# Hybrid four-branch attention layer with gating, merge and output projection

A Trainium2 kernel in Tile, and a series of changes to it. Each change is traced through the code, then its result is given.

The layer is a list of `units`, each one slab of weights. `emit_load` brings a slab into a `raw` slot, `emit_split` cuts it into a high part (`whi`, ScalarE) and a remainder (`wlo`, VectorE), TensorE multiplies it into a `pm` PSUM tile, and a post function reads that tile out. The loop over `units` loads three units ahead and splits `AHEAD` units ahead, and in each iteration `run_background` steps generators that hold the attention and normalization work before the unit's own matmuls are issued. The body runs under `tc.manual_schedule()`, so the order in which this loop issues work arranges the engines. Pools `ppool`, `p1` and `p2` are opened and closed in turn, and tiles of one tag share its slots.

## The inputs

The reference program's inputs, by name, type and shape:

~~~text
x_prompt: float32 [1, 256, 2048]
x_sample: float32 [1, 64, 2048]
cache_sb_k: float32 [1, 1, 128, 8, 64]
cache_sb_v: float32 [1, 1, 128, 8, 64]
cache_band_k: float32 [1, 1, 128, 8, 64]
cache_band_v: float32 [1, 1, 128, 8, 64]
cache_diff_k: float32 [1, 1, 128, 4, 2, 64]
cache_diff_v: float32 [1, 1, 128, 4, 128]
cache_mla_ckv: float32 [1, 1, 128, 128]
cache_mla_krope: float32 [1, 1, 128, 32]
norm_pre: float32 [1, 2048]
norm_post: float32 [1, 2048]
w_in: float32 [1, 2048, 15392]
band_bias: float32 [1, 513, 8]
t5_table: float32 [32, 4]
diff_lambda: float32 [1, 4, 64]
diff_subln: float32 [1, 128]
mla_q_norm: float32 [1, 384]
mla_w_q_up: float32 [1, 384, 768]
mla_kv_norm: float32 [1, 128]
mla_w_kv_up: float32 [1, 128, 1024]
w_branch: float32 [1, 4, 512, 2048]
w_out: float32 [1, 2048, 2048]
~~~

## The kernel

This version passes the check below. Parts that the changes do not touch are left out, as marked.

~~~python
import math
from contextlib import ExitStack
import numpy as np
import concourse.bass as bass
import concourse.tile as tile
from concourse import mybir
from concourse._compat import with_exitstack
F32 = mybir.dt.float32
F32R = mybir.dt.float32r
AF = mybir.ActivationFunctionType
OP = mybir.AluOpType
AX = mybir.AxisListType
D = 2048
KC = D // 128
SP = 256
SS = 64
T = SP + SS
PAST = 128
EPS = 1e-6
NEG = -1e30
DIN = 15392
COL_A, COL_B, COL_C, COL_D, COL_G, COL_M = 0, 1536, 3072, 4608, 5152, 7200
MLA_SCALE = 96.0 ** -0.5
LAM_INIT = 0.8 - 0.6 * math.exp(-0.0)
NCP = 128
C_TRI, C_MD, C_MS, C_CS, C_OH = 0, 128, 256, 384, 704
NCE = 1088
def make_consts():
# ... lines 29 to 48 left out
    ce[bucket, C_OH + np.arange(384)] = 1.0
    return cp, ce
@with_exitstack
def hybrid_streaming_kernel(ctx, tc, ins, outs):
    nc = tc.nc
    ctx.enter_context(tc.manual_schedule())
    PSUM = bass.MemoryType.PSUM
    def flat(ap, spec):
        return ap.rearrange(spec)
    x_p = flat(ins["x_prompt"], "b s d -> (b s) d")
    x_s = flat(ins["x_sample"], "b s d -> (b s) d")
    w_in = flat(ins["w_in"], "l d e -> (l d) e")
    w_out = flat(ins["w_out"], "l d e -> (l d) e")
# ... lines 62 to 67 left out
    def rows(ap):
        names = "l b s" + "".join(" d%d" % i for i in range(len(ap.shape) - 3))
        tail = " ".join("d%d" % i for i in range(len(ap.shape) - 3))
        return ap.rearrange(f"{names} -> (l b s) ({tail})")
    O = {k: v if len(v.shape) == 2 else rows(v) for k, v in outs.items() if k not in ("xp", "xs")}
    CKT = {"A": ins["sb_k_t"], "B": ins["band_k_t"], "C": ins["diff_k_t"]}
    CV = {"A": rows(ins["cache_sb_v"]), "B": rows(ins["cache_band_v"]), "C": rows(ins["cache_diff_v"])}
    OUTK = {"A": "o_sb_k_t", "B": "o_band_k_t", "C": "o_diff_k_t"}
    OUTV = {"A": ("sb_v_p", "sb_v_s"), "B": ("band_v_p", "band_v_s"), "C": ("diff_v_p", "diff_v_s")}
    cpool = ctx.enter_context(tc.tile_pool(name="cpool", bufs=1))
    wpool = ctx.enter_context(tc.tile_pool(name="wpool", bufs=1))
    xpool = ctx.enter_context(tc.tile_pool(name="xpool", bufs=1))
    sgpool = ctx.enter_context(tc.tile_pool(name="sgpool", bufs=1))
    dpool = ctx.enter_context(tc.tile_pool(name="dpool", bufs=1, space=bass.MemoryType.DRAM))
    psm = ctx.enter_context(tc.tile_pool(name="psm", bufs=2, space=PSUM))
    psa = ctx.enter_context(tc.tile_pool(name="psa", bufs=4, space=PSUM))
    def att():
        return psa.tile([128, 512], F32, name="att", tag="att", bufs=4)
    ppool_ctx = ExitStack()
    ppool = ppool_ctx.enter_context(tc.tile_pool(name="ppool", bufs=1))
    xt = ppool.tile([128, 3, D], F32, name="xt")
    xf = ppool.tile([128, KC, T], F32, name="xf")
    ident = cpool.tile([128, NCP], F32, name="ident")
    npre = cpool.tile([128, KC], F32, name="npre")
    nc.scalar.dma_start(npre, ins["norm_pre"].rearrange("l (k p) -> p (l k)", p=128))
    nc.scalar.dma_start(ident, ins["cp"])
    def load_x(a, b):
        nc.sync.dma_start(xf[:, a:b, :], ins["x_t"][a * 128:b * 128, :].rearrange("(k p) t -> p k t", p=128))
    npost = cpool.tile([128, KC], F32, name="npost")
    nc.scalar.dma_start(npost, ins["norm_post"].rearrange("l (k p) -> p (l k)", p=128))
    eps = cpool.tile([128, 1], F32, name="eps")
    nc.gpsimd.memset(eps, EPS)
    ones = cpool.tile([128, 128], F32, name="ones")
    nc.gpsimd.memset(ones, 1.0)
    xhi = xpool.tile([128, KC, T], F32R, name="xhi", tag="xhi")
    xlo = xpool.tile([128, KC, T], F32R, name="xlo", tag="xlo")
    gate = xpool.tile([128, 4, 4, T], F32, name="gate", tag="gate")
    rstat = cpool.tile([128, 8], F32, name="rstat")
    rbc = cpool.tile([128, 2, T], F32, name="rbc")
    def rb(n, i=0, rows=slice(0, 128), cols=slice(0, T)):
        w = cols.stop - cols.start
        r = rbc[rows, i:i + 1, cols]
        return r if n == 1 else r.to_broadcast([rows.stop - rows.start, n, w])
    def scaled(out, ps, n, i=0, rows=slice(0, 128), cols=slice(0, T)):
        nc.vector.tensor_tensor(out, ps, rb(n, i, rows, cols), op=OP.mult)
    NRAW, NHL = 4, 4
    units = []
    def std_unit(src, kn, cols, mm, post=None):
        units.append(dict(src=src, kn=kn, cols=cols, mm=mm, post=post))
    def emit_load(u, parts=((0, 1),)):
        kn, c = u["kn"], u["cols"]
        if "raw" not in u:
            u["raw"] = wpool.tile([128, 1024], F32, name="raw", tag="raw", bufs=NRAW)
        raw = u["raw"][:, :kn * c].rearrange("p (k c) -> p k c", k=kn)
        src = u["src"].rearrange("(k p) c -> p k c", p=128)
        for a, b in parts:
            k0, k1 = (0, kn) if (a, b) == (0, 1) else (a, b)
            nc.sync.dma_start(raw[:, k0:k1, :], src[:, k0:k1, :])
    def split_part(u, k0, k1):
        a, b = k0 * u["cols"], k1 * u["cols"]
        if "hi" not in u:
            u["hi"] = wpool.tile([128, 1024], F32R, name="whi", tag="whi", bufs=NHL)
            u["lo"] = wpool.tile([128, 1024], F32R, name="wlo", tag="wlo", bufs=NHL)
        h, l, raw = u["hi"][:, a:b], u["lo"][:, a:b], u["raw"][:, a:b]
        nc.scalar.activation(h, raw, AF.Copy)
        nc.vector.tensor_tensor(l, raw, h.bitcast(F32), op=OP.subtract)
    def emit_split(u):
        n = u["kn"] * u["cols"]
        hi = wpool.tile([128, 1024], F32R, name="whi", tag="whi", bufs=NHL)
        raw = u["raw"][:, :n]
        if u.get("pack"):
            hl = hi.rearrange("p (k o c) -> p k o c", o=2, c=u["cols"])
            raw = raw.rearrange("p (k c) -> p k c", c=u["cols"])
            nc.scalar.activation(hl[:, :, 0, :], raw, AF.Copy)
            nc.vector.tensor_tensor(hl[:, :, 1, :], raw, hl[:, :, 0, :].bitcast(F32), op=OP.subtract)
            u["hi"] = hi
            return
        lo = wpool.tile([128, 1024], F32R, name="wlo", tag="wlo", bufs=NHL)
        h, l = hi[:, :n], lo[:, :n]
        if u.get("perm"):
            raw = raw.rearrange("p (h t c) -> p t h c", t=2, c=64)
            h = h.rearrange("p (t h c) -> p t h c", t=2, c=64)
            l = l.rearrange("p (t h c) -> p t h c", t=2, c=64)
        nc.scalar.activation(h, raw, AF.Copy)
        nc.vector.tensor_tensor(l, raw, h.bitcast(F32), op=OP.subtract)
        u["hi"], u["lo"] = hi, lo
    def mm3(out, wh, wl, xh, xl, first, last):
        nc.tensor.matmul(out, wh, xh, start=first, stop=False)
        nc.tensor.matmul(out, wh, xl, start=False, stop=False)
        nc.tensor.matmul(out, wl, xh, start=False, stop=last)
    def group(wsrc, r0, c0, KN, xh, xl, post, x0=0, pers=4):
        box = {}
        def mk(j):
            def mm(u):
                if j == 0:
                    box["ps"] = psm.tile([128, 2, 512], F32, name="pm", tag="pm", bufs=2)
                ps = box["ps"]
                h = u["hi"][:, :pers * 256].rearrange("p (k c) -> p k c", c=256)
                l = u["lo"][:, :pers * 256].rearrange("p (k c) -> p k c", c=256)
                for kk in range(pers):
                    k = j * pers + kk
                    for m in range(2):
                        mm3(ps[:, m, :T], h[:, kk, m * 128:(m + 1) * 128], l[:, kk, m * 128:(m + 1) * 128],
                            xh()[:, x0 + k, :], xl()[:, x0 + k, :], k == 0, k == KN - 1)
            return mm
        for j in range(KN // pers):
            last = j == KN // pers - 1
            std_unit(wsrc[r0 + j * pers * 128:r0 + (j + 1) * pers * 128, c0:c0 + 256], pers, 256, mk(j),
                     (lambda: post(box["ps"])) if last else None)
    XH, XL = (lambda: xhi), (lambda: xlo)
    def win(c0, post):
        group(w_in, 0, c0, KC, XH, XL, post)
    later = []
    MAXH, STEPS = 2, 1
    slot = [0]
    def step(gens, active=None, steps=None):
        n = 0
        for g in list(gens if active is None else gens[:active]):
            if g[1] > slot[0] or (steps and n == steps):
                continue
            n += 1
            try:
                w = next(g[0])
                g[1] = slot[0] + (w or 1)
            except StopIteration:
                gens.remove(g)
    class Queue(list):
        def append(self, g):
            super().append([g, 0])
    light, heavy = Queue(), Queue()
    def defer(fn, n=2):
        later.append([slot[0] + n, fn])
    def run_background():
        for e in list(later):
            if e[0] <= slot[0]:
                later.remove(e)
                e[1]()
        step(light)
        step(heavy, 1 if slot[0] <= M["last_q"] else MAXH, STEPS)
    R = {}
    p1_ctx = ExitStack()
    def open_phase1():
        p1 = p1_ctx.enter_context(tc.tile_pool(name="p1", bufs=1))
        R["p1"] = p1
        ce = p1.tile([128, C_OH], F32, name="ce")
        nc.scalar.dma_start(ce, ins["ce"][:, 0:C_OH])
        oh = p1.tile([128, 384], F32, name="oh", tag="bp", bufs=2)
        nc.scalar.dma_start(oh, ins["ce"][:, C_OH:NCE])
        R["oh"] = oh
        R["ce"] = ce
        R["tri"] = ce[:, C_TRI:C_TRI + 128]
        mdz = p1.tile([128, 256], F32, name="mdz")
        nc.gpsimd.memset(mdz, 0.0)
        nc.gpsimd.memset(mdz[0:64, 192:256], NEG)
        R["mdz"] = mdz
        sm = p1.tile([128, 64], F32, name="smallp")
# ... lines 224 to 228 left out
        lv = p1.tile([128, 256], F32, name="lv", tag="lv")
        nc.scalar.dma_start(lv, bass.AP(tensor=dl.tensor, offset=dl.offset, ap=[[0, 128], [1, 256]]))
        R["lv"] = lv
        tab = p1.tile([128, 4], F32, name="tab")
# ... lines 233 to 235 left out
        scr = dpool.tile([128, 12, 384], F32, name="scr")
        R["scr"] = scr
        bb = ins["bb"]
        nc.scalar.dma_start(scr[:, 0:8, :], bass.AP(tensor=bb.tensor, offset=bb.offset,
                                                    ap=[[0, 128], [384, 8], [1, 384]]))
    def setup_small():
        yield 6
        sm, p1 = R["sm"], R["p1"]
        lv = R["lv"].rearrange("p (a b d) -> p a b d", a=2, b=2)
        pr = p1.tile([128, 2, 64], F32, name="lvp", tag="lvp")
        nc.vector.tensor_tensor(pr, lv[:, :, 0, :], lv[:, :, 1, :], op=OP.mult)
        nc.vector.tensor_reduce(sm[:, 8:10], pr, axis=AX.X, op=OP.add)
        nc.scalar.activation(sm[:, 10:12], sm[:, 8:10], AF.Exp)
        nc.vector.tensor_tensor(sm[:, 12:13], sm[:, 11:12], sm[:, 10:11], op=OP.subtract)
        nc.vector.tensor_scalar(sm[:, 13:14], sm[:, 12:13], -LAM_INIT, None, op0=OP.add)
        nc.vector.memset(sm[:, 14:15], 1.0)
        nc.vector.tensor_copy(sm[64:128, 14:15], sm[64:128, 13:14])
        nc.vector.tensor_scalar(sm[:, 15:16], sm[:, 4:5], 1.0 - LAM_INIT, None, op0=OP.mult)
        yield
        ps = att()
        nc.tensor.matmul(ps[0:4, :384], R["tab"], R["oh"], start=True, stop=True)
        t5 = p1.tile([4, 384], F32, name="t5", tag="t0", bufs=2)
        nc.vector.tensor_copy(t5, ps[0:4, :384])
        t5d = dpool.tile([4, 384], F32, name="t5d")
        nc.gpsimd.dma_start(t5d, t5)
        t = t5d[0]
        nc.gpsimd.dma_start(R["scr"][:, 8:12, :], bass.AP(tensor=t.tensor, offset=t.offset,
                                                          ap=[[0, 128], [384, 4], [1, 384]]))
    def toeplitz(dst, h, c0, n, r=128):
        s = R["scr"][0, h]
        nc.gpsimd.dma_start(dst, bass.AP(tensor=s.tensor, offset=s.offset + 127 + c0,
                                         ap=[[12 * 384 - 1, r], [1, n]]))
    def load_bias(heads):
        p1 = R["p1"]
        bp = p1.tile([128, 2, 256], F32, name="bp", tag="bp", bufs=2)
        bs = p1.tile([128, 192], F32, name="bs", tag="bs", bufs=2)
        for j, h in enumerate(heads):
            toeplitz(bp[:, j, :], h, 0, 256)
        for j in range(2):
            h = heads[j % len(heads)]
            toeplitz(bs[64 * j:64 * j + 64, 0:64], h, 128, 64, 64)
            toeplitz(bs[64 * j:64 * j + 64, 64:192], h, 0, 128, 64)
        for j in range(len(heads)):
            nc.gpsimd.memset(bp[0:64, j, 192:256], NEG)
        return bp, bs
    def copy_on(i, out, in_):
        if i % 2 == 0:
            nc.vector.tensor_copy(out, in_)
        else:
            nc.scalar.activation(out, in_, AF.Copy)
    def qblk(q, p):
        return q[:, p, 256:384]
    def softmax_front(S, SSp, bias, bsamp, scale, z, mx, st):
        for j in range(2):
            b = bias[j]
            nc.vector.tensor_tensor_reduce(z[:, j * 384:j * 384 + 128], S[j][:, 0:128], b[:, 128:256], scale, -3e38,
                                           OP.add, OP.max, mx[:, 2 * j:2 * j + 1])
            nc.vector.tensor_tensor_reduce(z[:, j * 384 + 128:j * 384 + 384], S[j][:, 128:384], b, scale, -3e38,
                                           OP.add, OP.max, mx[:, 2 * j + 1:2 * j + 2])
        nc.vector.tensor_tensor_reduce(z[:, 768:960], SSp[:, 0:192], bsamp, scale, -3e38,
                                       OP.add, OP.max, mx[:, 4:5])
        nc.vector.tensor_scalar(mx[:, 5:10], mx[:, 0:5], -1.0, None, op0=OP.mult)
        for c, (a, b) in enumerate(BLK):
            nc.scalar.activation(z[:, a:b], z[:, a:b], AF.Exp, bias=mx[:, 5 + c:6 + c], accum_out=st[:, c:c + 1])
    BLK = ((0, 128), (128, 384), (384, 512), (512, 768), (768, 960))
    def pv64(z1, v, vc, n, p, first_use):
# ... lines 302 to 316 left out
    def put(n, m, o):
        if done.get(("g", n, m)):
            nc.vector.tensor_tensor(gate[:, n, m, :], o, gate[:, n, m, :], op=OP.mult)
        else:
            nc.scalar.activation(gate[:, n, m, :], o, AF.Copy)
        done[("o", n, m)] = True
    def gate_post(n, m0):
        def post(ps):
            s = R["p1"].tile([128, 2, T], F32, name="sg1", tag="rt", bufs=1)
            scaled(s, ps[:, :, :T], 2)
            fresh = not done.get(("o", n, m0)) and not done.get(("o", n, m0 + 1))
            if fresh:
                nc.scalar.activation(gate[:, n, m0:m0 + 2, :], s, AF.Silu)
            else:
                nc.scalar.activation(s, s, AF.Silu)
            for i in range(2):
                m = m0 + i
                if done.get(("o", n, m)):
                    nc.vector.tensor_tensor(gate[:, n, m, :], gate[:, n, m, :], s[:, i, :], op=OP.mult)
                elif not fresh:
                    nc.vector.tensor_copy(gate[:, n, m, :], s[:, i, :])
                done[("g", n, m)] = True
        return post
    def transposes_pt(z):
        p1 = R["p1"]
        zt = p1.tile([128, 1024], F32, name="zt", tag="t1", bufs=2)
# ... lines 343 to 350 left out
        copy_on(1, zt[:, 768:1024], tp[:, 0:256])
        return zt
    def attn_softmax(kind, n, hf, p, q, k, v, bias_heads=None):
        p1 = R["p1"]
        if kind == "D":
            yield 2
        if bias_heads is not None:
            bp, bsamp = load_bias(bias_heads)
            bias = [bp[:, 0], bp[:, 1 if len(bias_heads) > 1 else 0]]
        else:
            bias = [R["mdz"]] * 2
            bsamp = R["mdz"][:, 0:192]
        z = p1.tile([128, 1024], F32, name="z", tag="t0", bufs=2)
        mx = p1.tile([128, 16], F32, name="mx", tag="mx", bufs=4)
        st = p1.tile([128, 16], F32, name="st", tag="st", bufs=4)
        S = [att(), att()]
        SSp = att()
        if kind == "D":
# ... lines 369 to 375 left out
            scale = MLA_SCALE
        else:
            for j in range(2):
                nc.tensor.matmul(S[j][:, 0:128], q[:, p, j * 384:j * 384 + 128], k[:, p, 0:128], start=True, stop=True)
# ... lines 380 to 387 left out
        if kind != "C":
            for c, (a, b) in enumerate(BLK):
                nc.vector.tensor_scalar(z[:, a:b], z[:, a:b], rs[:, c:c + 1], None, op0=OP.mult)
            yield 2
            zt = transposes_pt(z)
            yield 2
            pv64(zt, v, p * 128, n, 2 * hf + p, False)
            return
        sm = R["sm"]
        nc.vector.tensor_scalar(st[:, 13:15], rs[:, 2:4], sm[:, 13:14], None, op0=OP.mult)
        nc.vector.tensor_tensor(st[:, 15:16], rs[:, 4:5], sm[:, 14:15], op=OP.mult)
        for c in range(2):
            a, b = BLK[c]
            nc.vector.tensor_scalar(z[:, a:b], z[:, a:b], rs[:, c:c + 1], None, op0=OP.mult)
            nc.vector.scalar_tensor_tensor(z[:, a:b], z[:, 384 + a:384 + b], st[:, 13 + c:14 + c], z[:, a:b],
                                           op0=OP.mult, op1=OP.add)
        nc.vector.tensor_scalar(z[:, 768:960], z[:, 768:960], st[:, 15:16], None, op0=OP.mult)
        yield 2
        zt = p1.tile([128, 1024], F32, name="zt", tag="t1", bufs=2)
# ... lines 407 to 421 left out
        oc = p1.tile([128, 3, T], F32, name="oc", tag="t2", bufs=2)
# ... lines 423 to 432 left out
    def rnorm(dst, ss, n):
        nc.scalar.activation(dst, ss, AF.Sqrt, bias=eps, scale=1.0 / n)
        nc.vector.reciprocal(dst, dst)
    def attn_stick(n, hf, p, q, k, v):
        p1 = R["p1"]
        t0 = p1.tile([128, 1024], F32, name="a0", tag="t0", bufs=2)
        t1 = p1.tile([128, 1024], F32, name="a1", tag="t1", bufs=2)
        t2 = p1.tile([128, 1024], F32, name="a2", tag="t2", bufs=2)
        S = [att(), att(), att()]
# ... lines 442 to 457 left out
        def mask(t):
            d = t[:, 0:768].rearrange("p (j b c) -> p j b c", j=2, b=3)[:, :, 0:3:2, :]
            md = R["ce"][:, C_MD:C_MD + 128].rearrange("p (j b c) -> p j b c", j=1, b=1).to_broadcast([128, 2, 2, 128])
            nc.vector.tensor_tensor(d, d, md, op=OP.mult)
            nc.vector.tensor_tensor(t[:, 896:1024], t[:, 896:1024], R["ce"][:, C_MS:C_MS + 128], op=OP.mult)
        mask(t2)
        yield 2
        L = [att(), att(), att()]
# ... lines 466 to 481 left out
    def half_branch(kind, n, hf, col):
        H = {}
        def post_q(ps):
            p1 = R["p1"]
            q = p1.tile([128, 2, 640], F32, name="q", tag="q", bufs=3)
            nc.gpsimd.memset(q[64:128, :, 0:320], 0.0)
            nc.gpsimd.memset(q[0:64, :, 320:640], 0.0)
            h0, h1 = slice(0, 64), slice(64, 128)
            scaled(q[0:64, :, 0:320], ps[0:64, :, :T], 2, 1, h0)
            scaled(q[64:128, :, 384:640], ps[64:128, :, 0:256], 2, 1, h1, slice(0, 256))
            scaled(q[64:128, :, 320:384], ps[64:128, :, 256:320], 2, 1, h1, slice(256, 320))
            H["q"] = q
        def post_k(ps):
            p1 = R["p1"]
            k = p1.tile([128, 2, 448], F32, name="k", tag="k", bufs=5)
            H["k"] = k
            scaled(k[:, :, 0:320], ps[:, :, :T], 2)
            f = slice(hf * 256, hf * 256 + 256)
            nc.gpsimd.dma_start(k[:, :, 320:448], CKT[kind][f, :].rearrange("(a p) t -> p a t", p=128))
            defer(lambda: nc.sync.dma_start(O[OUTK[kind]][f, :].rearrange("(a p) t -> p a t", p=128), k[:, :, 0:320]))
        def post_v(ps):
            p1 = R["p1"]
            vt = p1.tile([128, 2, T], F32, name="vt", tag="vt", bufs=1)
            nc.scalar.activation(vt, ps[:, :, :T], AF.Copy)
            v = p1.tile([128, 4, 256], F32, name="v", tag="v", bufs=3)
            H["v"] = v
            nc.gpsimd.memset(v[64:128, 3, :], 0.0)
            nc.gpsimd.dma_start(v[:, 2, :], CV[kind][:, hf * 256:hf * 256 + 256])
            light.append(v_prep(vt))
# ... lines 511 to 525 left out
            def store():
                nc.sync.dma_start(O[OUTV[kind][0]][:, c0:c0 + 256].rearrange("(t p) c -> p t c", p=128), v[:, 0:2, :])
                r0 = 64 if kind == "B" else 0
                nc.sync.dma_start(O[OUTV[kind][1]][r0:r0 + 64, c0:c0 + 256], v[0:64, 3, :])
# ... lines 530 to 539 left out
    M = {}
    def post_d1(ps):
        p1 = R["p1"]
        M["qd"] = p1.tile([128, 3, T], F32, name="qd", tag="t0", bufs=2)
        M["kvd"] = p1.tile([128, 3, T], F32, name="kvd", tag="t1", bufs=2)
        scaled(M["kvd"][:, 0:1, :], ps[:, 1:2, :T], 1)
        scaled(M["qd"][:, 2:3, :], ps[:, 0:1, :T], 1)
        nc.scalar.activation(M["kvd"][:, 1, :], M["kvd"][:, 0, :], AF.Square)
        M["pc"] = p1.tile([128, 128], F32, name="pc", tag="pc")
        nc.gpsimd.dma_start(M["pc"], ins["ckv_t"])
        M["kr"] = sgpool.tile([96, 448], F32, name="kr", tag="sg", bufs=4)
        nc.gpsimd.dma_start(M["kr"][64:96, T:448], ins["krope_t"])
        light.append(kv_norm())
    def kv_norm():
# ... lines 554 to 560 left out
        M["ch"] = sgpool.tile([128, 448], F32R, name="ch", tag="sg", bufs=4)
        M["cl"] = sgpool.tile([128, 448], F32R, name="cl", tag="sg", bufs=4)
# ... lines 563 to 567 left out
    def post_d0(ps):
        p1 = R["p1"]
        qd = M["qd"]
        scaled(qd[:, 0:2, :], ps[:, :, :T], 2)
        sq = p1.tile([128, 3, T], F32, name="sq", tag="t2", bufs=2)
        nc.scalar.activation(sq, qd, AF.Square)
        M["sq"] = sq
        light.append(q_norm())
    def q_norm():
# ... lines 577 to 584 left out
        M["qh"] = p1.tile([128, 3, T], F32R, name="qh", tag="t1", bufs=2)
        M["ql"] = p1.tile([128, 3, T], F32R, name="ql", tag="t2", bufs=2)
# ... lines 587 to 591 left out
    def krope_units():
        box = {}
        def mk(j):
            def mm(u):
                if j == 0:
                    box["ps"] = psm.tile([128, 2, 512], F32, name="pm", tag="pm", bufs=2)
                h = u["hi"].rearrange("p (k c) -> p k c", c=128)
                ps = box["ps"][:, 0, :T]
                for kk in range(8):
                    k = 8 * j + kk
                    nc.tensor.matmul(ps, h[:, kk, :], xhi[:, k, :], start=k == 0, stop=False)
                    nc.tensor.matmul(ps, h[:, kk, :], xlo[:, k, :], start=False, stop=k == 15)
            return mm
        def post():
            p1, ps, ce, kr = R["p1"], box["ps"], R["ce"], M["kr"]
            ka = p1.tile([96, 2, T], F32, name="ka", tag="rt", bufs=1)
            nc.scalar.activation(ka[0:64, 0, :], ps[64:128, 0, :T], AF.Copy)
            nc.vector.tensor_tensor(ka[0:64, 0, :], ka[0:64, 0, :], ps[0:64, 0, :T], op=OP.add)
            nc.vector.tensor_tensor(ka[0:64, 0, :], ka[0:64, 0, :], rbc[0:64, 0, :], op=OP.mult)
            nc.vector.tensor_tensor(kr[64:96, 0:T], ka[0:32, 0, :], ce[0:32, C_CS:C_CS + T], op=OP.mult)
            nc.vector.tensor_tensor(ka[64:96, 1, :], ka[32:64, 0, :], ce[32:64, C_CS:C_CS + T], op=OP.mult)
            nc.vector.tensor_tensor(kr[64:96, 0:T], kr[64:96, 0:T], ka[64:96, 1, :], op=OP.add)
            defer(lambda: nc.sync.dma_start(O["o_krope_t"], kr[64:96, 0:T]))
# ... lines 615 to 617 left out
    def kv_unit(hf):
        def mm(u):
# ... lines 620 to 622 left out
            ps = psm.tile([128, 2, 512], F32, name="pm", tag="pm", bufs=2)
# ... lines 624 to 626 left out
            v = p1.tile([128, 4, 256], F32, name="v", tag="v", bufs=3)
# ... lines 628 to 630 left out
            TT = ((0, 128, 0), (128, 128, 1), (320, 128, 2), (256, 64, 3))
# ... lines 632 to 635 left out
            for i in range(2):
                k = p1.tile([96, 2, 448], F32, name="kd", tag="k", bufs=5)
# ... lines 638 to 642 left out
            for i in range(2):
                nc.vector.tensor_copy(M["k", 2 * hf + i][64:96],
                                      M["kr"][64:96].rearrange("p (o c) -> p o c", o=1).to_broadcast([32, 2, 448]))
        units.append(dict(src=w_kvup[:, hf * 512:(hf + 1) * 512], kn=1, cols=512, mm=mm, post=None, perm=True))
    def q_unit(p):
        box = {}
        def mm(u):
            h = u["hi"][:, :768].rearrange("p (k c) -> p k c", c=256)
            l = u["lo"][:, :768].rearrange("p (k c) -> p k c", c=256)
            ps = psm.tile([128, 2, 512], F32, name="pm", tag="pm", bufs=2)
            box["ps"] = ps
            for j in range(2):
                for k in range(3):
                    mm3(ps[:, j, :T], h[:, k, j * 128:(j + 1) * 128], l[:, k, j * 128:(j + 1) * 128],
                        M["qh"][:, k, :], M["ql"][:, k, :], k == 0, k == 2)
        def post():
            p1, ps, ce = R["p1"], box["ps"], R["ce"]
            if p % 2 == 0:
                M["q"] = p1.tile([96, 4, T], F32, name="qm", tag="q", bufs=3)
            q = M["q"]
            i = 2 * (p % 2)
            c = ce[64:96, C_CS:C_CS + T].rearrange("p (o c) -> p o c", o=1).to_broadcast([32, 2, T])
            s = ce[96:128, C_CS:C_CS + T].rearrange("p (o c) -> p o c", o=1).to_broadcast([32, 2, T])
            t = p1.tile([96, 2, T], F32, name="rt", tag="rt", bufs=1)
            nc.scalar.activation(q[0:64, i:i + 2, :], ps[0:64, :, :T], AF.Copy)
            nc.vector.tensor_tensor(q[64:96, i:i + 2, :], ps[64:96, :, :T], c, op=OP.mult)
            nc.vector.tensor_tensor(t[64:96], ps[96:128, :, :T], s, op=OP.mult)
            nc.vector.tensor_tensor(q[64:96, i:i + 2, :], q[64:96, i:i + 2, :], t[64:96], op=OP.add)
            heavy.append(attn_softmax("D", 3, p // 2, p % 2, q, M["k", p], M["v", p // 2]))
        units.append(dict(src=w_qup[:, p * 256:(p + 1) * 256], kn=3, cols=256, mm=mm, post=post))
    win(COL_D + 256, post_d1)
    win(COL_D, post_d0)
    krope_units()
    def gates(n, m):
        win(COL_G + n * 512 + m * 256, gate_post(n, 2 * m))
# ... lines 678 to 688 left out
    q_unit(3)
    M["last_q"] = len(units)
    for f in half_branch("A", 0, 1, COL_A) + half_branch("B", 1, 0, COL_B):
        f()
# ... lines 693 to 702 left out
    for m in range(2):
        gates(2, m)
    n_phase1 = len(units)
    P2 = {}
    p2_ctx = ExitStack()
    SG = {}
    def merge_post(n):
        def post(ps):
            s = sgpool.tile([128, 2, T], F32, name="sg", tag="sg", bufs=4)
            scaled(s, ps[:, :, :T], 2)
            nc.scalar.activation(s, s, AF.Sigmoid)
            SG[n] = s
        return post
    def open_phase2():
        while light or heavy or later:
            slot[0] += 1
            run_background()
        p1_ctx.close()
        pool = p2_ctx.enter_context(tc.tile_pool(name="p2", bufs=1))
        P2["ghi"] = pool.tile([128, 16, T], F32R, name="ghi")
        P2["glo"] = pool.tile([128, 16, T], F32R, name="glo")
        P2["yhi"] = pool.tile([128, 16, T], F32R, name="yhi")
        P2["ylo"] = pool.tile([128, 16, T], F32R, name="ylo")
        P2["pool"] = pool
    def split_gated(n):
        def fn():
            g = gate[:, n]
            h, l = P2["ghi"][:, 4 * n:4 * n + 4, :], P2["glo"][:, 4 * n:4 * n + 4, :]
            for m in range(4):
                nc.scalar.activation(h[:, m], g[:, m], AF.Copy)
                nc.vector.tensor_tensor(l[:, m], g[:, m], h[:, m].bitcast(F32), op=OP.subtract)
        return fn
    def branch_post(i, n, dp):
        def post(ps):
            if "scr" not in P2:
                P2["scr"] = xpool.tile([128, 4936], F32, name="scr2", tag="gate")
                P2["n"] = 0
            scr = P2["scr"]
            def part(c):
                return scr[:, 2048 + c * 640:2688 + c * 640].rearrange("p (a t) -> p a t", a=2)
            if i == 0:
                P2["acc"] = part(dp % 2)
                nc.vector.tensor_tensor(P2["acc"], ps[:, :, :T], SG[n], op=OP.mult)
                return
            acc = P2["acc"]
            P2["n"] += 1
            t = part(2 + P2["n"] % 2)
            nc.vector.tensor_tensor(t, ps[:, :, :T], SG[n], op=OP.mult)
            nc.vector.tensor_tensor(acc, acc, t, op=OP.add)
            if i == 3:
                yh, yl = P2["yhi"][:, 2 * dp:2 * dp + 2, :], P2["ylo"][:, 2 * dp:2 * dp + 2, :]
                nc.scalar.activation(yh, acc, AF.Copy)
                nc.vector.tensor_tensor(yl, acc, yh.bitcast(F32), op=OP.subtract)
        return post
    GH, GL = (lambda: P2["ghi"]), (lambda: P2["glo"])
    order = (3, 0, 1, 2)
    pre = {}
    for dp in range(8):
        def branch(i, n):
            group(w_br, n * 512, dp * 256, 4, GH, GL, branch_post(i, n, dp), x0=4 * n)
        if dp == 0:
            for n in order:
                win(COL_M + n * D, merge_post(n))
            base = len(units) - 4
            for i in range(4):
                pre[base + i] = ([open_phase2] if i == 0 else []) + [split_gated(order[i])]
            for i, n in enumerate(order):
                branch(i, n)
        else:
            for i, n in enumerate(order):
                win(COL_M + n * D + dp * 256, merge_post(n))
                branch(i, n)
    E = {}
    def open_phase3():
        ytp = xpool.tile([128, 2, D], F32, name="ytp", tag="xhi")
        xrp = xpool.tile([128, 2, D], F32, name="xrp", tag="xlo")
        gs = P2["scr"][:, 0:2048].rearrange("p (a c) -> p a c", a=2)
        E["y"], E["ys"] = ytp, gs[:, 0]
        E["x"], E["xs"] = xrp, gs[:, 1]
        nc.sync.dma_start(xrp, x_p.rearrange("(t p) d -> p t d", p=128))
        for h in range(2):
            nc.sync.dma_start(gs[64 * h:64 * h + 64, 1], x_s[:, h * 1024:(h + 1) * 1024])
        E["acc"] = P2["scr"][:, 4608:4928]
        E["fin"] = P2["scr"][:, 4928:4936]
    def out_post(g):
        def post(ps):
            yg = sgpool.tile([128, 2, T], F32, name="yg", tag="sg", bufs=4)
            sq = P2["scr"][:, 2048 + (g % 4) * 640:2688 + (g % 4) * 640].rearrange("p (a t) -> p a t", a=2)
            for i in range(2):
                nc.scalar.activation(sq[:, 1 - i, :], ps[:, 1 - i, :T], AF.Square)
                nc.vector.tensor_scalar(yg[:, i, :], ps[:, i, :T], npost[:, 2 * g + i:2 * g + i + 1], None, op0=OP.mult)
            if g == 0:
                nc.vector.tensor_tensor(E["acc"], sq[:, 0, :], sq[:, 1, :], op=OP.add)
            else:
                for i in range(2):
                    nc.vector.tensor_tensor(E["acc"], E["acc"], sq[:, i, :], op=OP.add)
            if g == 6:
                nc.scalar.activation(E["fin"][:, 6:7], eps, AF.Sqrt)
            def tr():
                e = 2 * g
                for t in range(2):
                    tp = att()
                    for i in range(2):
                        nc.tensor.transpose(tp[:, i * 128:(i + 1) * 128], yg[:, i, t * 128:(t + 1) * 128], ident)
                    nc.scalar.activation(E["y"][:, t, e * 128:(e + 2) * 128], tp[:, 0:256], AF.Copy)
                tp = att()
                for i in range(2):
                    nc.tensor.transpose(tp[0:64, i * 128:(i + 1) * 128], yg[:, i, 256:320], ident)
                r, c = (0, e) if e < 8 else (64, e - 8)
                nc.scalar.activation(E["ys"][r:r + 64, c * 128:(c + 2) * 128], tp[0:64, 0:256], AF.Copy)
            E["tr"] = tr
            if g < 7:
                def gen():
                    yield
                    tr()
                light.append(gen())
        return post
    YH, YL = (lambda: P2["yhi"]), (lambda: P2["ylo"])
    pre[len(units)] = [open_phase3]
    for g in range(8):
        group(w_out, 0, g * 256, KC, YH, YL, out_post(g))
    load_x(0, 2)
    emit_load(units[0], ((0, 2),))
    load_x(2, 4)
    emit_load(units[0], ((2, 4),))
    load_x(4, 8)
    emit_load(units[1])
    load_x(8, 12)
    emit_load(units[2])
    load_x(12, 16)
    junk = ppool.tile([128, D], F32, name="junk")
    TN = ((0, 128), (1, 128), (2, 64))
    def x_chunk(a, b):
        for k in range(a, b):
            nc.scalar.activation(xhi[:, k, :], xf[:, k, :], AF.Copy, scale=npre[:, k:k + 1])
            nc.vector.scalar_tensor_tensor(xlo[:, k, :], xf[:, k, :], npre[:, k:k + 1], xhi[:, k, :].bitcast(F32),
                                           op0=OP.mult, op1=OP.subtract)
    def load_xt(t):
        n = TN[t][1]
        nc.sync.dma_start(xt[:n, t, :], x_p[t * 128:(t + 1) * 128, :] if t < 2 else x_s)
    def x_stat(t):
        if t < 2:
            nc.scalar.activation(junk, xt[:, t, :], AF.Square, accum_out=rstat[:, t:t + 1])
        else:
            nc.vector.scalar_tensor_tensor(junk[0:64], xt[0:64, 2, :], 1.0, xt[0:64, 2, :], op0=OP.mult, op1=OP.mult,
                                           accum_out=rstat[0:64, 2:3])
    def x_rms():
        nc.scalar.activation(rstat[:, 3:5], rstat[:, 0:2], AF.Sqrt, bias=eps, scale=1.0 / D)
        nc.scalar.activation(rstat[0:64, 5:6], rstat[0:64, 2:3], AF.Sqrt, bias=eps[0:64], scale=1.0 / D)
        nc.vector.reciprocal(rstat[:, 3:5], rstat[:, 3:5])
        nc.vector.reciprocal(rstat[0:64, 5:6], rstat[0:64, 5:6])
    def x_rbc():
        tp = att()
        for t, n in TN:
            nc.tensor.transpose(tp[:, t * 128:t * 128 + n], rstat[:n, 3 + t:4 + t].to_broadcast([n, 128]), ident[:n, :n])
        nc.scalar.activation(rbc[:, 0, :], tp[:, :T], AF.Copy)
        nc.vector.tensor_scalar(rbc[:, 1, :], tp[:, :T], 0.125, None, op0=OP.mult)
        ppool_ctx.close()
        open_phase1()
        light.append(setup_small())
        nc.gpsimd.dma_start(O["o_band_k_past"], rows(ins["cache_band_k"])[64:128, :])
        nc.gpsimd.dma_start(O["band_v_s"][0:64, :], CV["B"][64:128, :])
    early = {0: [lambda: load_xt(0), lambda: x_chunk(8, 12)], 1: [lambda: load_xt(1), lambda: x_chunk(12, 16)],
             2: [lambda: load_xt(2)], 4: [lambda: x_stat(2), lambda: x_stat(0)], 5: [lambda: x_stat(1)], 6: [x_rms]}
    late = {7: x_rbc}
    late_post = {3: 7}
    AHEAD = NHL - 1
    x_chunk(0, 2)
    split_part(units[0], 0, 2)
    x_chunk(2, 4)
    split_part(units[0], 2, 4)
    x_chunk(4, 8)
    for i in range(1, AHEAD):
        emit_split(units[i])
    for i, u in enumerate(units):
        slot[0] = i
        if i + NRAW - 1 < len(units):
            emit_load(units[i + NRAW - 1])
        for fn in pre.get(i, ()):
            fn()
        for fn in early.get(i, ()):
            fn()
        if i + AHEAD < len(units):
            emit_split(units[i + AHEAD])
        if i in late:
            late[i]()
        run_background()
        u["mm"](u)
        for j, at in late_post.items():
            if at == i:
                units[j]["post"]()
        if u["post"] and i not in late_post:
            u["post"]()
    E["tr"]()
    fin, acc = E["fin"], E["acc"]
    ps = att()
    for t in range(2):
        nc.tensor.matmul(ps[:, 2 * t:2 * t + 2], acc[:, t * 128:(t + 1) * 128], ones[:, 0:2], start=True, stop=True)
    for h in range(2):
        nc.tensor.matmul(ps[64 * h:64 * h + 64, 4:6], acc[:, 256:320], ones[:, 0:2], start=True, stop=True)
    nc.scalar.activation(fin[:, 0:6], ps[:, 0:6], AF.Sqrt, bias=eps, scale=1.0 / D)
    nc.vector.reciprocal(fin[:, 0:6], fin[:, 0:6])
    for t in range(2):
        for a, b in (((0, 512), (512, 1024), (1024, 2048)) if t == 0 else ((0, 1024), (1024, 2048))):
            y = E["y"][:, t, a:b]
            nc.vector.scalar_tensor_tensor(y, y, fin[:, 2 * t:2 * t + 1], E["x"][:, t, a:b], op0=OP.mult, op1=OP.add)
            nc.sync.dma_start(o_xp[t * 128:(t + 1) * 128, a:b], y)
    for c in range(2):
        a, b = c * 512, (c + 1) * 512
        y = E["ys"][:, a:b]
        nc.vector.scalar_tensor_tensor(y, y, fin[:, 4:5], E["xs"][:, a:b], op0=OP.mult, op1=OP.add)
        for h in range(2):
            nc.sync.dma_start(o_xs[:, h * 1024 + a:h * 1024 + b], y[64 * h:64 * h + 64])
    p2_ctx.close()
_INS = ["x_prompt", "x_sample", "cache_sb_v", "cache_band_k", "cache_band_v", "cache_diff_v",
        "norm_pre", "norm_post", "w_in", "t5_table",
        "diff_lambda", "diff_subln", "mla_q_norm", "mla_kv_norm", "mla_w_kv_up", "w_branch", "w_out"]
_OUTS = [("xp", (1, SP, D)), ("xs", (1, SS, D)),
# ... lines 921 to 924 left out
def kernel(**inputs):
# ... lines 926 to 929 left out
    arrays["bb"] = np.ascontiguousarray(np.asarray(inputs["band_bias"])[0, 511:127:-1, :].T)
    x_p, x_s = np.asarray(inputs["x_prompt"])[0], np.asarray(inputs["x_sample"])[0]
    arrays["x_t"] = np.ascontiguousarray(np.concatenate([x_p, x_s]).T)
    for n in ("sb_k", "band_k", "diff_k", "mla_ckv", "mla_krope"):
        arrays[n.replace("mla_", "") + "_t"] = np.ascontiguousarray(np.asarray(inputs["cache_" + n])[0, 0].reshape(PAST, -1).T)
# ... lines 935 to 940 left out
    for n, a in arrays.items():
        feed[f"in_{n}"] = a
        ins[n] = nc.dram_tensor(f"in_{n}", a.shape, mybir.dt.from_np(a.dtype), kind="ExternalInput").ap()
    for n, s in _OUTS:
        outs[n] = nc.dram_tensor(f"out_{n}", s, F32, kind="ExternalOutput").ap()
# ... lines 946 to 949 left out
    def token_major(a, shape):
        a = np.ascontiguousarray(a.T)
        return a[:SP].reshape(1, 1, SP, *shape), a[SP:].reshape(1, 1, SS, *shape)
    sb_k_p, sb_k_s = token_major(o["o_sb_k_t"], (8, 64))
    band_k_p, band_k_new = token_major(o["o_band_k_t"], (8, 64))
# ... lines 955 to 957 left out
    krope_p, krope_s = token_major(o["o_krope_t"], (32,))
    return (o["xp"], o["xs"], sb_k_p, o["sb_v_p"], band_k_p, o["band_v_p"], diff_k_p, o["diff_v_p"], ckv_p, krope_p,
            sb_k_s, o["sb_v_s"], band_k_s, o["band_v_s"], diff_k_s, o["diff_v_s"], ckv_s, krope_s)
~~~

## The check

Each version is built for the chip and then run in the instruction-level simulator with its race detector on. The run must end, and the outputs must be finite and agree with the reference within bounds. A version can fail by a data race (a PSUM bank conflict among them), a semaphore race, a deadlock, NaN or inf, wrong values, a read of memory that it has not written, or a refusal by the build. The simulator fills memory that was never written with NaN and refuses most reads of bytes that still belong to an earlier tile. Tile gives a tile its slot at its first write; tiles of one tag take their slots in the order in which the code first writes them, while other ready work may be reordered; a deadlock over slots is found when the kernel is built.

## Change 1, to the kernel above

~~~diff
--- before.py
+++ after.py
@@ -110,7 +110,7 @@
         return r if n == 1 else r.to_broadcast([rows.stop - rows.start, n, w])
     def scaled(out, ps, n, i=0, rows=slice(0, 128), cols=slice(0, T)):
         nc.vector.tensor_tensor(out, ps, rb(n, i, rows, cols), op=OP.mult)
-    NRAW, NHL = 4, 4
+    NRAW, NHL = 4, 3
     units = []
     def std_unit(src, kn, cols, mm, post=None):
         units.append(dict(src=src, kn=kn, cols=cols, mm=mm, post=post))
@@ -211,7 +211,7 @@
         R["p1"] = p1
         ce = p1.tile([128, C_OH], F32, name="ce")
         nc.scalar.dma_start(ce, ins["ce"][:, 0:C_OH])
-        oh = p1.tile([128, 384], F32, name="oh", tag="bp", bufs=2)
+        oh = p1.tile([128, 384], F32, name="oh", tag="rt", bufs=1)
         nc.scalar.dma_start(oh, ins["ce"][:, C_OH:NCE])
         R["oh"] = oh
         R["ce"] = ce
@@ -734,19 +734,13 @@
         return fn
     def branch_post(i, n, dp):
         def post(ps):
-            if "scr" not in P2:
-                P2["scr"] = xpool.tile([128, 4936], F32, name="scr2", tag="gate")
-                P2["n"] = 0
-            scr = P2["scr"]
-            def part(c):
-                return scr[:, 2048 + c * 640:2688 + c * 640].rearrange("p (a t) -> p a t", a=2)
+            pool = P2["pool"]
             if i == 0:
-                P2["acc"] = part(dp % 2)
+                P2["acc"] = pool.tile([128, 2, T], F32, name="acc", tag="acc", bufs=2)
                 nc.vector.tensor_tensor(P2["acc"], ps[:, :, :T], SG[n], op=OP.mult)
                 return
             acc = P2["acc"]
-            P2["n"] += 1
-            t = part(2 + P2["n"] % 2)
+            t = pool.tile([128, 2, T], F32, name="yt", tag="yt", bufs=2)
             nc.vector.tensor_tensor(t, ps[:, :, :T], SG[n], op=OP.mult)
             nc.vector.tensor_tensor(acc, acc, t, op=OP.add)
             if i == 3:
@@ -776,18 +770,19 @@
     def open_phase3():
         ytp = xpool.tile([128, 2, D], F32, name="ytp", tag="xhi")
         xrp = xpool.tile([128, 2, D], F32, name="xrp", tag="xlo")
-        gs = P2["scr"][:, 0:2048].rearrange("p (a c) -> p a c", a=2)
+        gs = xpool.tile([128, 2, 1024], F32, name="gs", tag="gate")
         E["y"], E["ys"] = ytp, gs[:, 0]
         E["x"], E["xs"] = xrp, gs[:, 1]
         nc.sync.dma_start(xrp, x_p.rearrange("(t p) d -> p t d", p=128))
         for h in range(2):
             nc.sync.dma_start(gs[64 * h:64 * h + 64, 1], x_s[:, h * 1024:(h + 1) * 1024])
-        E["acc"] = P2["scr"][:, 4608:4928]
-        E["fin"] = P2["scr"][:, 4928:4936]
+        E["acc"] = P2["pool"].tile([128, T], F32, name="sacc", tag="sacc")
+        E["fin"] = P2["pool"].tile([128, 8], F32, name="fin", tag="fin")
     def out_post(g):
         def post(ps):
+            pool = P2["pool"]
             yg = sgpool.tile([128, 2, T], F32, name="yg", tag="sg", bufs=4)
-            sq = P2["scr"][:, 2048 + (g % 4) * 640:2688 + (g % 4) * 640].rearrange("p (a t) -> p a t", a=2)
+            sq = pool.tile([128, 2, T], F32, name="ysq", tag="yt", bufs=2)
             for i in range(2):
                 nc.scalar.activation(sq[:, 1 - i, :], ps[:, 1 - i, :T], AF.Square)
                 nc.vector.tensor_scalar(yg[:, i, :], ps[:, i, :T], npost[:, 2 * g + i:2 * g + i + 1], None, op0=OP.mult)
@@ -830,6 +825,8 @@
     load_x(8, 12)
     emit_load(units[2])
     load_x(12, 16)
+    nc.sync.dma_start(xt[:, 0:2, :], x_p.rearrange("(t p) d -> p t d", p=128))
+    nc.sync.dma_start(xt[0:64, 2, :], x_s)
     junk = ppool.tile([128, D], F32, name="junk")
     TN = ((0, 128), (1, 128), (2, 64))
     def x_chunk(a, b):
@@ -837,16 +834,11 @@
             nc.scalar.activation(xhi[:, k, :], xf[:, k, :], AF.Copy, scale=npre[:, k:k + 1])
             nc.vector.scalar_tensor_tensor(xlo[:, k, :], xf[:, k, :], npre[:, k:k + 1], xhi[:, k, :].bitcast(F32),
                                            op0=OP.mult, op1=OP.subtract)
-    def load_xt(t):
-        n = TN[t][1]
-        nc.sync.dma_start(xt[:n, t, :], x_p[t * 128:(t + 1) * 128, :] if t < 2 else x_s)
-    def x_stat(t):
-        if t < 2:
-            nc.scalar.activation(junk, xt[:, t, :], AF.Square, accum_out=rstat[:, t:t + 1])
-        else:
-            nc.vector.scalar_tensor_tensor(junk[0:64], xt[0:64, 2, :], 1.0, xt[0:64, 2, :], op0=OP.mult, op1=OP.mult,
-                                           accum_out=rstat[0:64, 2:3])
-    def x_rms():
+    def x_stats():
+        nc.scalar.activation(junk, xt[:, 0, :], AF.Square, accum_out=rstat[:, 0:1])
+        nc.vector.scalar_tensor_tensor(junk[0:64], xt[0:64, 2, :], 1.0, xt[0:64, 2, :], op0=OP.mult, op1=OP.mult,
+                                       accum_out=rstat[0:64, 2:3])
+        nc.scalar.activation(junk, xt[:, 1, :], AF.Square, accum_out=rstat[:, 1:2])
         nc.scalar.activation(rstat[:, 3:5], rstat[:, 0:2], AF.Sqrt, bias=eps, scale=1.0 / D)
         nc.scalar.activation(rstat[0:64, 5:6], rstat[0:64, 2:3], AF.Sqrt, bias=eps[0:64], scale=1.0 / D)
         nc.vector.reciprocal(rstat[:, 3:5], rstat[:, 3:5])
@@ -862,37 +854,35 @@
         light.append(setup_small())
         nc.gpsimd.dma_start(O["o_band_k_past"], rows(ins["cache_band_k"])[64:128, :])
         nc.gpsimd.dma_start(O["band_v_s"][0:64, :], CV["B"][64:128, :])
-    early = {0: [lambda: load_xt(0), lambda: x_chunk(8, 12)], 1: [lambda: load_xt(1), lambda: x_chunk(12, 16)],
-             2: [lambda: load_xt(2)], 4: [lambda: x_stat(2), lambda: x_stat(0)], 5: [lambda: x_stat(1)], 6: [x_rms]}
-    late = {7: x_rbc}
-    late_post = {3: 7}
-    AHEAD = NHL - 1
+    early = {0: lambda: x_chunk(8, 12), 1: lambda: x_chunk(12, 16), 3: x_stats}
+    late = {6: x_rbc}
+    late_post = {3: 6}
+    AHEAD = 2
     x_chunk(0, 2)
     split_part(units[0], 0, 2)
     x_chunk(2, 4)
     split_part(units[0], 2, 4)
     x_chunk(4, 8)
-    for i in range(1, AHEAD):
-        emit_split(units[i])
+    emit_split(units[1])
     for i, u in enumerate(units):
         slot[0] = i
         if i + NRAW - 1 < len(units):
             emit_load(units[i + NRAW - 1])
         for fn in pre.get(i, ()):
             fn()
-        for fn in early.get(i, ()):
-            fn()
+        if i in early:
+            early[i]()
         if i + AHEAD < len(units):
             emit_split(units[i + AHEAD])
         if i in late:
             late[i]()
         run_background()
         u["mm"](u)
+        if u["post"] and i not in late_post:
+            u["post"]()
         for j, at in late_post.items():
             if at == i:
                 units[j]["post"]()
-        if u["post"] and i not in late_post:
-            u["post"]()
     E["tr"]()
     fin, acc = E["fin"], E["acc"]
     ps = att()
~~~

The change cuts `NHL` to 3, puts `oh` on tag `rt`, moves late-phase scratch from `scr2` into pool tiles, loads `xt` up front, merges the statistics into `x_stats` and runs `x_rbc` one unit earlier. Two things are to be checked: whether three `whi` and `wlo` slots suffice with `AHEAD` at 2, and whether `setup_small`'s read of `oh` precedes the first write of `ka`.

In iteration `i` the loop calls `emit_split(units[i + AHEAD])` with `AHEAD = 2`, so unit `i + 2` takes the `whi` slot of unit `i - 1`. That unit's matmuls were issued in iteration `i - 1`. Units on the `pack` path take no `wlo` tile, which only lengthens that tag's distance. Three slots suffice.

`x_rbc` calls `open_phase1` at unit 6, and the DMA into `oh` takes the only `rt` slot. `setup_small` meets `yield 6` in iteration 6, resumes in 12, meets the bare `yield`, and issues the matmul on `R["oh"]` in 13. The two `win` groups fill units 0 to 7 and `krope_units` fills 8 and 9, so its post writes `ka`, tag `rt`, in iteration 9.

That ScalarE Copy waits for the `oh` matmul, which stands behind unit 12's matmuls. Unit 12 is split by a ScalarE Copy issued in iteration 10, behind the one into `ka`. The Trainium skill's PSUM page gives ScalarE a strict FIFO and matmuls program order. One slot, held by `oh`: the circle closes.

Verdict: it deadlocks.

Result: the version deadlocked.

~~~text
DeadlockException: Deadlock detected!
Tile ka_499 (needed by I-500, InstActivation from kernel.py::608) is waiting for a slot of tag 'rt' of pool 'p1' (bufs=1); all of that tag's slots are held by oh_360.
If the tiles on a line above must be live at the same time, raise bufs= for their tag or give some of them another tag.
  line 936, in kernel: with tile.TileContext(nc) as tc:
~~~

## Change 2, to the kernel above

~~~diff
--- before.py
+++ after.py
@@ -110,7 +110,7 @@
         return r if n == 1 else r.to_broadcast([rows.stop - rows.start, n, w])
     def scaled(out, ps, n, i=0, rows=slice(0, 128), cols=slice(0, T)):
         nc.vector.tensor_tensor(out, ps, rb(n, i, rows, cols), op=OP.mult)
-    NRAW, NHL = 4, 4
+    NRAW, NHL = 4, 3
     units = []
     def std_unit(src, kn, cols, mm, post=None):
         units.append(dict(src=src, kn=kn, cols=cols, mm=mm, post=post))
@@ -734,19 +734,13 @@
         return fn
     def branch_post(i, n, dp):
         def post(ps):
-            if "scr" not in P2:
-                P2["scr"] = xpool.tile([128, 4936], F32, name="scr2", tag="gate")
-                P2["n"] = 0
-            scr = P2["scr"]
-            def part(c):
-                return scr[:, 2048 + c * 640:2688 + c * 640].rearrange("p (a t) -> p a t", a=2)
+            pool = P2["pool"]
             if i == 0:
-                P2["acc"] = part(dp % 2)
+                P2["acc"] = pool.tile([128, 2, T], F32, name="acc", tag="acc", bufs=2)
                 nc.vector.tensor_tensor(P2["acc"], ps[:, :, :T], SG[n], op=OP.mult)
                 return
             acc = P2["acc"]
-            P2["n"] += 1
-            t = part(2 + P2["n"] % 2)
+            t = pool.tile([128, 2, T], F32, name="yt", tag="yt", bufs=2)
             nc.vector.tensor_tensor(t, ps[:, :, :T], SG[n], op=OP.mult)
             nc.vector.tensor_tensor(acc, acc, t, op=OP.add)
             if i == 3:
@@ -776,18 +770,19 @@
     def open_phase3():
         ytp = xpool.tile([128, 2, D], F32, name="ytp", tag="xhi")
         xrp = xpool.tile([128, 2, D], F32, name="xrp", tag="xlo")
-        gs = P2["scr"][:, 0:2048].rearrange("p (a c) -> p a c", a=2)
+        gs = xpool.tile([128, 2, 1024], F32, name="gs", tag="gate")
         E["y"], E["ys"] = ytp, gs[:, 0]
         E["x"], E["xs"] = xrp, gs[:, 1]
         nc.sync.dma_start(xrp, x_p.rearrange("(t p) d -> p t d", p=128))
         for h in range(2):
             nc.sync.dma_start(gs[64 * h:64 * h + 64, 1], x_s[:, h * 1024:(h + 1) * 1024])
-        E["acc"] = P2["scr"][:, 4608:4928]
-        E["fin"] = P2["scr"][:, 4928:4936]
+        E["acc"] = P2["pool"].tile([128, T], F32, name="sacc", tag="sacc")
+        E["fin"] = P2["pool"].tile([128, 8], F32, name="fin", tag="fin")
     def out_post(g):
         def post(ps):
+            pool = P2["pool"]
             yg = sgpool.tile([128, 2, T], F32, name="yg", tag="sg", bufs=4)
-            sq = P2["scr"][:, 2048 + (g % 4) * 640:2688 + (g % 4) * 640].rearrange("p (a t) -> p a t", a=2)
+            sq = pool.tile([128, 2, T], F32, name="ysq", tag="yt", bufs=2)
             for i in range(2):
                 nc.scalar.activation(sq[:, 1 - i, :], ps[:, 1 - i, :T], AF.Square)
                 nc.vector.tensor_scalar(yg[:, i, :], ps[:, i, :T], npost[:, 2 * g + i:2 * g + i + 1], None, op0=OP.mult)
@@ -830,6 +825,8 @@
     load_x(8, 12)
     emit_load(units[2])
     load_x(12, 16)
+    nc.sync.dma_start(xt[:, 0:2, :], x_p.rearrange("(t p) d -> p t d", p=128))
+    nc.sync.dma_start(xt[0:64, 2, :], x_s)
     junk = ppool.tile([128, D], F32, name="junk")
     TN = ((0, 128), (1, 128), (2, 64))
     def x_chunk(a, b):
@@ -837,16 +834,11 @@
             nc.scalar.activation(xhi[:, k, :], xf[:, k, :], AF.Copy, scale=npre[:, k:k + 1])
             nc.vector.scalar_tensor_tensor(xlo[:, k, :], xf[:, k, :], npre[:, k:k + 1], xhi[:, k, :].bitcast(F32),
                                            op0=OP.mult, op1=OP.subtract)
-    def load_xt(t):
-        n = TN[t][1]
-        nc.sync.dma_start(xt[:n, t, :], x_p[t * 128:(t + 1) * 128, :] if t < 2 else x_s)
-    def x_stat(t):
-        if t < 2:
-            nc.scalar.activation(junk, xt[:, t, :], AF.Square, accum_out=rstat[:, t:t + 1])
-        else:
-            nc.vector.scalar_tensor_tensor(junk[0:64], xt[0:64, 2, :], 1.0, xt[0:64, 2, :], op0=OP.mult, op1=OP.mult,
-                                           accum_out=rstat[0:64, 2:3])
-    def x_rms():
+    def x_stats():
+        nc.scalar.activation(junk, xt[:, 0, :], AF.Square, accum_out=rstat[:, 0:1])
+        nc.vector.scalar_tensor_tensor(junk[0:64], xt[0:64, 2, :], 1.0, xt[0:64, 2, :], op0=OP.mult, op1=OP.mult,
+                                       accum_out=rstat[0:64, 2:3])
+        nc.scalar.activation(junk, xt[:, 1, :], AF.Square, accum_out=rstat[:, 1:2])
         nc.scalar.activation(rstat[:, 3:5], rstat[:, 0:2], AF.Sqrt, bias=eps, scale=1.0 / D)
         nc.scalar.activation(rstat[0:64, 5:6], rstat[0:64, 2:3], AF.Sqrt, bias=eps[0:64], scale=1.0 / D)
         nc.vector.reciprocal(rstat[:, 3:5], rstat[:, 3:5])
@@ -862,37 +854,35 @@
         light.append(setup_small())
         nc.gpsimd.dma_start(O["o_band_k_past"], rows(ins["cache_band_k"])[64:128, :])
         nc.gpsimd.dma_start(O["band_v_s"][0:64, :], CV["B"][64:128, :])
-    early = {0: [lambda: load_xt(0), lambda: x_chunk(8, 12)], 1: [lambda: load_xt(1), lambda: x_chunk(12, 16)],
-             2: [lambda: load_xt(2)], 4: [lambda: x_stat(2), lambda: x_stat(0)], 5: [lambda: x_stat(1)], 6: [x_rms]}
-    late = {7: x_rbc}
-    late_post = {3: 7}
-    AHEAD = NHL - 1
+    early = {0: lambda: x_chunk(8, 12), 1: lambda: x_chunk(12, 16), 3: x_stats}
+    late = {6: x_rbc}
+    late_post = {3: 6}
+    AHEAD = 2
     x_chunk(0, 2)
     split_part(units[0], 0, 2)
     x_chunk(2, 4)
     split_part(units[0], 2, 4)
     x_chunk(4, 8)
-    for i in range(1, AHEAD):
-        emit_split(units[i])
+    emit_split(units[1])
     for i, u in enumerate(units):
         slot[0] = i
         if i + NRAW - 1 < len(units):
             emit_load(units[i + NRAW - 1])
         for fn in pre.get(i, ()):
             fn()
-        for fn in early.get(i, ()):
-            fn()
+        if i in early:
+            early[i]()
         if i + AHEAD < len(units):
             emit_split(units[i + AHEAD])
         if i in late:
             late[i]()
         run_background()
         u["mm"](u)
+        if u["post"] and i not in late_post:
+            u["post"]()
         for j, at in late_post.items():
             if at == i:
                 units[j]["post"]()
-        if u["post"] and i not in late_post:
-            u["post"]()
     E["tr"]()
     fin, acc = E["fin"], E["acc"]
     ps = att()
~~~

The change cuts `NHL` to 3, replaces the `scr2` carve-outs with pool tiles, loads `xt` up front, merges the statistics into `x_stats` and runs `x_rbc` and the delayed post at unit 6. Two things are to be checked: whether each `whi` and `wlo` slot's last matmul precedes the split that reuses it, and whether `rbc` is written before any post reads it.

Before the loop, `split_part` and `emit_split(units[1])` fill two of the three `whi` and `wlo` slots, and iteration 0 fills the third with unit 2. From then on iteration `i` splits unit `i + 2` into the slot of unit `i - 1`, whose matmuls were issued in iteration `i - 1`. Every reuse follows its last reader; `pack` units skip `wlo`.

`x_stats` in iteration 3 reads `xt`, loaded before the loop. `x_rbc` in iteration 6 writes both rows of `rbc` through `late[i]()`, ahead of any post there. Among units 0 to 6 only unit 3 carries a post, delayed to 6; `post_d0` follows at 7. So `rbc` is written first, and the delayed post frees a `pm` slot before unit 8 asks for a third tile.

The new tiles bring `p2` to 4 × 20480 + 4 × 2560 + 1280 + 32 = 93472 bytes. With `wpool` 40960, `xpool` 61440, `sgpool` 10240 and `cpool` near 3750, that is about 205 KiB of the 208 on the Trainium skill's SBUF page.

Verdict: it passes the check.

Result: the version passed the check.

## Change 3, to the kernel above

~~~diff
--- before.py
+++ after.py
@@ -211,7 +211,7 @@
         R["p1"] = p1
         ce = p1.tile([128, C_OH], F32, name="ce")
         nc.scalar.dma_start(ce, ins["ce"][:, 0:C_OH])
-        oh = p1.tile([128, 384], F32, name="oh", tag="bp", bufs=2)
+        oh = p1.tile([128, 384], F32, name="oh", tag="rt", bufs=1)
         nc.scalar.dma_start(oh, ins["ce"][:, C_OH:NCE])
         R["oh"] = oh
         R["ce"] = ce
~~~

The change moves the `oh` tile from tag `bp`, which has two slots, to tag `rt`, which has one. Two things are to be checked: whether `setup_small`'s matmul on `oh` is issued before `ka` in `krope_units` needs the `rt` slot, and whether the matmuls ahead of that read can get their `pm` slots without waiting on `ka`.

`open_phase1` runs inside `x_rbc` at unit 7, and the DMA into `oh` takes the single `rt` slot. `setup_small` meets `yield 6` in iteration 7, resumes in 13, meets the bare `yield`, and issues the matmul on `R["oh"]` in 14. `krope_units` fills units 8 and 9, and its post writes `ka`, tag `rt`, in iteration 9. The read comes five iterations after the need.

`pm` has two slots. `post_d0` reads one tile out in iteration 7, so the first group after `krope_units` can start. The other slot holds the krope sums until the Copy into `ka` and the add after it read them, so it stays taken.

The matmul on `oh` also stands behind unit 13's. Unit 13's `whi` is written by a ScalarE Copy from `emit_split(units[13])` in iteration 10, behind the Copy into `ka`; the Trainium skill's PSUM page gives ScalarE a strict FIFO and matmuls program order. So `ka` waits for `oh`, `oh` for its matmul, the matmul for unit 13, and unit 13 for a Copy behind `ka`. The `rt` slot is never freed: deadlock.

Verdict: it deadlocks.

Result: the version deadlocked.

~~~text
DeadlockException: Deadlock detected!
Tile ka_493 (needed by I-494, InstActivation from kernel.py::608) is waiting for a slot of tag 'rt' of pool 'p1' (bufs=1); all of that tag's slots are held by oh_394.
If the tiles on a line above must be live at the same time, raise bufs= for their tag or give some of them another tag.
  line 946, in kernel: with tile.TileContext(nc) as tc:
~~~

## Change 4, on top of change 2

~~~diff
--- before.py
+++ after.py
@@ -211,7 +211,7 @@
         R["p1"] = p1
         ce = p1.tile([128, C_OH], F32, name="ce")
         nc.scalar.dma_start(ce, ins["ce"][:, 0:C_OH])
-        oh = p1.tile([128, 384], F32, name="oh", tag="bp", bufs=2)
+        oh = p1.tile([128, 384], F32, name="oh", tag="sg1", bufs=1)
         nc.scalar.dma_start(oh, ins["ce"][:, C_OH:NCE])
         R["oh"] = oh
         R["ce"] = ce
@@ -322,7 +322,7 @@
         done[("o", n, m)] = True
     def gate_post(n, m0):
         def post(ps):
-            s = R["p1"].tile([128, 2, T], F32, name="sg1", tag="rt", bufs=1)
+            s = R["p1"].tile([128, 2, T], F32, name="sg1", tag="sg1", bufs=1)
             scaled(s, ps[:, :, :T], 2)
             fresh = not done.get(("o", n, m0)) and not done.get(("o", n, m0 + 1))
             if fresh:
~~~

The change gives `gate_post`'s tile `s` its own one-slot tag `sg1` in place of `rt`, and moves `oh` from tag `bp` to that tag. Two things are to be checked: whether `setup_small`'s matmul on `oh` is issued before `gate_post` first writes `s`, and whether pool `p1` with the added `sg1` slot fits in SBUF beside the other open pools.

`x_rbc` runs at unit 6, so `setup_small` steps in iterations 6, 12 and 13 and issues the matmul on `R["oh"]` in `run_background()` of iteration 13. `gates` is defined after `krope_units()`, whose units are 8 and 9, so the first gate group begins no earlier than unit 10. A `win` group is `KC` / 4 = 4 units, which puts its post at unit 13 or later. In an iteration `run_background()` precedes both `u["mm"](u)` and the post, so the read of `oh` is issued before `s` is first written. In the printed lines tag `rt` now serves only `ka` and the `t` of `q_unit`, each used up inside its own post.

The `sg1` slot takes 2 × 320 × 4 = 2560 bytes; `rt` and `bp` keep their sizes. The printed `p1` tiles come to 87568 bytes, or 90128 with `sg1`. Beside them are open `wpool` at 40960 with three `whi` and `wlo` slots, `xpool` at 61440, `sgpool` at 10240 and `cpool` near 3750. That is about 202 KiB of 208 usable, and the first kernel places `p1` without `sg1` beside a `wpool` 8192 bytes larger, so `p1` is placed.

Verdict: it passes the check.

Result: the version passed the check.

## Change 5, to the kernel above

~~~diff
--- before.py
+++ after.py
@@ -110,7 +110,7 @@
         return r if n == 1 else r.to_broadcast([rows.stop - rows.start, n, w])
     def scaled(out, ps, n, i=0, rows=slice(0, 128), cols=slice(0, T)):
         nc.vector.tensor_tensor(out, ps, rb(n, i, rows, cols), op=OP.mult)
-    NRAW, NHL = 4, 4
+    NRAW, NHL = 4, 3
     units = []
     def std_unit(src, kn, cols, mm, post=None):
         units.append(dict(src=src, kn=kn, cols=cols, mm=mm, post=post))
~~~

The change lowers `NHL` from 4 to 3, which leaves three slots each for `whi` and `wlo` and makes `AHEAD` 2. Two things are to be checked: whether the last matmul on each `whi` and `wlo` slot is issued before the `emit_split` that reuses it, and whether each `raw` slot is split before the `emit_load` that refills it.

`AHEAD = NHL - 1` becomes 2, and `range(1, AHEAD)` splits only unit 1 before the loop, after the two `split_part` calls for unit 0. Iteration 0 puts unit 2 in the third slot. From iteration 1 on, unit `i + 2` takes the slot of unit `i - 1`, whose matmuls `u["mm"](u)` issued in iteration `i - 1`. No matmul of unit `i - 1` needs a later split, so the slot comes free. `pack` units use no `wlo` tile, so that tag's reuse is further apart.

`raw` keeps four slots. Units 0 to 2 are loaded before the loop and iteration 0 loads unit 3. From iteration 1 on, `emit_load(units[i + NRAW - 1])` refills the slot of unit `i - 1`. Units 0 and 1 are split before the loop and unit `m` from 2 on in iteration `m - 2`, so unit `i - 1` was split by iteration `i - 3` or before the loop. The split in iteration `i` reads unit `i + 2`, loaded in iteration `i - 1` or before.

In the printed lines `NHL` sets nothing else; the `early`, `late` and `late_post` tables keep their units.

Verdict: it passes the check.

Result: the version passed the check.
